# A change to a kernel

A Trainium2 kernel in raw Bass for eight cores. Each change is traced through the code before it is run; then its result is given, and at the end why.

## The inputs

From the reference program:

~~~python
D_MODEL = 1024
BATCH = 16
SEQ = 2048
DEPTH = 2
N_META = 16
POOL_WINDOWS = (2, 4, 8, 16)
POOL_GROUP = 128
POOL_WIDTH = POOL_GROUP * len(POOL_WINDOWS)
N_HEADS = 16
QK_NOPE = 64
QK_ROPE = 32
V_DIM = 64
Q_RANK = 256
KV_RANK = 128
QK_DIM = QK_NOPE + QK_ROPE
ATT_WIDTH = N_HEADS * V_DIM
SM_SCALE = QK_DIM ** -0.5
ROPE_THETA = 10000.0
Q_BLOCK = 128
D_FF = -(-8 * D_MODEL // (3 * 256)) * 256
NORM_EPS = 1e-6
MASK_VALUE = -1e30
IN_SIZES = (POOL_WIDTH, Q_RANK, KV_RANK, QK_ROPE, D_MODEL, D_MODEL)
D_IN = POOL_WIDTH + Q_RANK + KV_RANK + QK_ROPE + 2 * D_MODEL
IN_OFFSETS = (POOL_WIDTH,
              POOL_WIDTH + Q_RANK,
              POOL_WIDTH + Q_RANK + KV_RANK,
              POOL_WIDTH + Q_RANK + KV_RANK + QK_ROPE,
              POOL_WIDTH + Q_RANK + KV_RANK + QK_ROPE + D_MODEL)
kernel_name = "hybrid_pool_mla_gated_block"
def setup_inputs(seed: int = 0) -> dict:
    key = jax.random.key(seed)
    ks = jax.random.split(key, 20)
    def w(k, shape, fan_in):
        return jax.random.normal(k, shape, jnp.float32) * (fan_in ** -0.5)
    def gain(k, shape):
        return 1.0 + 0.05 * jax.random.normal(k, shape, jnp.float32)
    return {
        "x": jax.random.normal(ks[0], (BATCH, SEQ, D_MODEL), jnp.float32),
        "meta_tokens": jax.random.normal(ks[1], (N_META, D_MODEL), jnp.float32),
        "norm_mix_g": gain(ks[2], (DEPTH, D_MODEL)),
        "w_in": w(ks[3], (DEPTH, D_MODEL, D_IN), D_MODEL),
        "pool_w": w(ks[4], (DEPTH, len(POOL_WINDOWS), POOL_GROUP, POOL_GROUP), POOL_GROUP),
        "pool_scale": gain(ks[5], (DEPTH, POOL_WIDTH)),
        "q_norm_g": gain(ks[6], (DEPTH, Q_RANK)),
        "kv_norm_g": gain(ks[7], (DEPTH, KV_RANK)),
        "w_uq": w(ks[8], (DEPTH, Q_RANK, N_HEADS * QK_DIM), Q_RANK),
        "w_ukv": w(ks[9], (DEPTH, KV_RANK, N_HEADS * (QK_NOPE + V_DIM)), KV_RANK),
        "w_pa": w(ks[10], (DEPTH, POOL_WIDTH, D_MODEL), POOL_WIDTH),
        "w_pb": w(ks[11], (DEPTH, ATT_WIDTH, D_MODEL), ATT_WIDTH),
        "w_o": w(ks[12], (DEPTH, D_MODEL, D_MODEL), D_MODEL),
        "norm_ffn_g": gain(ks[13], (DEPTH, D_MODEL)),
        "w_gate": w(ks[14], (DEPTH, D_MODEL, D_FF), D_MODEL),
        "w_up": w(ks[15], (DEPTH, D_MODEL, D_FF), D_MODEL),
        "w_down": w(ks[16], (DEPTH, D_FF, D_MODEL), D_FF),
        "final_norm_g": gain(ks[17], (D_MODEL,)),
    }
~~~

## The kernel

This version passes the check below. Parts that the changes do not touch are left out, as marked.

~~~python
import collections
import numpy as np
from contextlib import ExitStack
import concourse.bass as bass
import concourse.mybir as mybir
from concourse.bass_utils import run_bass_kernel_spmd
F32 = mybir.dt.float32
BF16 = mybir.dt.bfloat16
AF = mybir.ActivationFunctionType
ALU = mybir.AluOpType
D = 1024
KC = 8
NM = 16
SEQ = 2048
L = NM + SEQ
LP = 17 * 128
NS = 2
NCORES = 8
DEPTH = 2
# ... lines 20 to 25 left out
NT_LAYER = 34
TW = 4096
KT = [(128 * i, 128) for i in range(17)]
T512 = [(0, 512), (512, 512), (1024, 512), (1536, 512), (2048, 16)]
QB = [(0, 512), (512, 512), (1024, 512), (1536, 512), (2048, 16)]
VW = 66
BLK = 344
NB = 6
# ... lines 34 to 37 left out
SM_GMIX, SM_GFFN, SM_PSC, SM_QG, SM_KVG, SM_GFIN, SM_N = 0, 8, 16, 20, 22, 23, 31
# ... lines 39 to 41 left out
def blocks_of(t0, n):
    return range(t0 // BLK, (min(t0 + n, L) - 1) // BLK + 1)
PASSES = [(0, (0, 1)), (0, (2, 3, 4)), (1, tuple(range(5))), (2, tuple(range(5))), (3, tuple(range(5)))]
VISITS = [(p, n, hd, qbs) for p, (n, qbs) in enumerate(PASSES) for hd in range(NH)]
def attention_tiles():
    tiles, spans = [], []
    for v, (p, n, hd, qbs) in enumerate(VISITS):
        begin = len(tiles)
        for qb in qbs:
            q0, qn = QB[qb]
            if qn == 16:
                tiles.append((v, qb, None, True, True))
            else:
                nk = (q0 + qn) // 128
                tiles += [(v, qb, ki, ki == 0, ki == nk - 1) for ki in range(nk)]
        spans.append((begin, len(tiles)))
    return tiles, spans
TILES, TILE_SPAN = attention_tiles()
def key_parts(v):
    return (0, 1) if VISITS[v][3] == (0, 1) else (0, 1, 2, 3, 4)
# ... lines 62 to 67 left out
class Plan:
# ... lines 69 to 91 left out
    def count(self):
        self.nth, self.nth_of = {}, {}
        kinds, of = collections.Counter(), collections.Counter()
        for st in self.steps:
            kinds[st[0]] += 1
            of[st[:2]] += 1
            assert st not in self.nth, st
            self.nth[st] = kinds[st[0]]
            self.nth_of[st] = of[st[:2]]
    @staticmethod
    def weight_order():
        order = [(0, TW, ("z", 1, 0, NB - 1, 3)), (3, TW, ("u", 0, 3, 1))]
        for k, (s, l, sp) in enumerate(SPANS):
            base = l * NT_LAYER
            order += [(base + 4 + j, 3072, ("pb", k, j, 1)) for j in range(KC)]
            order += [(base + 12 + i, TW, ("wo", k, 1, 4 * i + 3)) for i in range(2)]
            order += [(base + 14 + i, TW, ("fu", k, 2 * i + 1, 1)) for i in range(FC // 2)]
            order += [(base + 25 + m, FC * 128, ("dn", k, m, 1)) for m in range(KC)]
            if k + 1 < len(SPANS):
                order.append((SPANS[k + 1][1] * NT_LAYER + 3, TW, ("u", k + 1, 3, 1)))
            if l + 1 < DEPTH:
                order.append((base + NT_LAYER, TW, ("z", s, l + 1, 2 * sp + 1, 3)))
        return order
    def place_weights(self):
        ends = [LAT_ENDS, -1, -1]
        self.buffer, self.before, self.turn_of = [0], [None], [1]
# ... lines 118 to 135 left out
    def take(self, idx, name, most=3):
        t = self.taken
        assert self.weights[t][0] == idx, (t, self.weights[t], idx)
        self.taken += 1
        self.ask(t + most)
        assert self.asked > t
        self.tile_of[name] = t
    def emit(self, step):
        assert step not in self.emitted, step
# ... lines 145 to 163 left out
        for cost, st in steps:
# ... lines 165 to 168 left out
        t, cost, st = self.lanes[lane].popleft()
# ... lines 170 to 214 left out
                hold = 0.0
                x = fill[j]
                j += 1
                done_f += x[0]
            x[1]()
            c = x[2] if len(x) > 2 else x[0]
            if c:
                self.passed(c)
    def projections(self, v):
        p, n, hd, qbs = VISITS[v]
# ... lines 225 to 237 stand in the diff
            if i == 1 and len(value_parts(v)) == 1:
                out.append(v_unit(0))
            if i >= 2 and len(value_parts(v)) == 3:
                out.append(v_unit(i - 2))
        return out
    def attention(self, v0, v1, ahead, drain):
        def score(t):
            b = (0, 1, 2, 7)[self.sring % (4 if self.deep else 3)]
            self.sring += 1
            self.in_bank(b, ("score", t))
            self.emit(("score", t))
        def values(t):
            v, qb, ki, first, final = TILES[t]
            hd = VISITS[v][2]
# ... lines 252 to 256 left out
            if final:
                self.emit(("finish", v, qb))
                if hd % 2 == 1:
# ... lines 260 to 269 left out
        def step(t):
            later(t - LAG + 1)
            if t < TILE_SPAN[v1 - 1][1]:
                score(t)
# ... lines 274 to 280 left out
        def tile_cost(t):
            v, qb, ki, first, final = TILES[t]
            return 17 * 27.0 if ki is None else mm_ns(1, 512 - max(0, ki * 128 - QB[qb][0]))
        def value_cost(t):
            v, qb, ki, first, final = TILES[t]
            return 17 * 29.0 if ki is None else 29.0 * (4 - max(0, ki - QB[qb][0] // 128))
        units = []
        for v in range(v0, v1):
            begin, end = TILE_SPAN[v]
# ... lines 290 to 295 left out
            assert not nxt
# ... lines 297 to 311 left out
    def latents(self, s, l, i, split):
# ... lines 313 to 321 left out
        def q_norm():
            if split:
                self.emit(("zsq", s, l, i, 2))
            self.group("qn", s, l, i)
            soon("q", [(590.0, ("cq", s, l, i, j)) for j in range(2)])
        def k_norm():
            self.group("kn", s, l, i)
            soon("k", [(590.0, ("ck", s, l, i)), (2100.0, ("rope", s, l, i))])
# ... lines 330 to 346 left out
    def first_alone(self, count):
        do = self.emit
# ... lines 349 to 369 left out
        do(("wa", 0, 0))
        do(("wa", 1, 1))
# ... lines 372 to 512 left out
    def turn_units(self, k):
        s, l, sp = SPANS[k]
        last = l == DEPTH - 1
        do = self.emit
# ... lines 517 to 535 left out
        u0, t0 = self.latents(s, l + 1, 2 * sp, False)
        u1, t1 = self.latents(s, l + 1, 2 * sp + 1, False)
        return (u[:1] + tile + u[1:3] + nrm[:1] + u[3:4] + nrm[1:] + u[4:] + ready(0) + u0 + t0 + ready(1) + u1 + t1
# ... lines 539 to 566 left out
    def query_blocks(i):
        return [qb for qb, (q0, qn) in enumerate(QB) if q0 < (i + 1) * BLK and q0 + qn > i * BLK]
# ... lines 569 to 617 left out
    def normed(self, e, b):
        return self.nth[("nrm", b, e, KC - 1)]
class Engine:
    def __init__(self, eng):
        self.do = eng
        self.seen = {}
    def wait_ge(self, sem, value):
        if self.seen.get(sem.name, 0) < value:
            self.seen[sem.name] = value
            self.do.wait_ge(sem, value)
def masked(qb, ki):
    return ki is None or ki * 128 >= QB[qb][0]
def build_program():
    nc = bass.Bass("TRN2", target_bir_lowering=False)
    dram = lambda n, s, d, k: nc.dram_tensor(n, s, d, kind=k).ap()
    xT = dram("xT", [NS, D, SEQ], F32, "ExternalInput")
    metaT = dram("metaT", [128, KC * NM], F32, "ExternalInput")
    wst = dram("wst", [DEPTH * NT_LAYER, 128, TW], F32, "ExternalInput")
    smalls_d = dram("smalls", [128, DEPTH * SM_N], F32, "ExternalInput")
    poolw_d = dram("poolw", [DEPTH, 4, 128, 128], F32, "ExternalInput")
    rope_d = dram("rope", [128, L], F32, "ExternalInput")
# ... lines 639 to 641 left out
    hS = dram("hS", [NS, NB, 128, KC * BLK], F32, "Internal")
    nS = dram("nS", [NS * DEPTH, NB, 128, KC * BLK], BF16, "Internal")
    bS = dram("bS", [NS * DEPTH, 128, KC, L], BF16, "Internal")
    fS = dram("fS", [DEPTH, KC, 128, 512], BF16, "Internal")
    P = Plan()
    use, nth, nth_of = P.use, P.nth, P.nth_of
    mask_nth = {}
    for st in P.steps:
        if st[0] == "score" and masked(*TILES[st[1]][1:3]):
            mask_nth[st[1]] = len(mask_nth) + 1
    ffn_order = [st[1:] for st in P.steps if st[0] == "ff"]
# ... lines 653 to 659 stand in the diff
        sems = lambda n, k: [sem("%s%d" % (n, i)) for i in range(k)]
        rope = sbt("rope", [128, L], F32)
        ones = sbt("ones", [128, 128], BF16)
        ident = sbt("ident", [128, 128], BF16)
        meta = sbt("meta", [128, KC * NM], F32)
        meta3 = meta[:, :].rearrange("p (c t) -> p c t", c=KC)
        smalls = sbt("smalls", [128, DEPTH * SM_N], F32)
        invc = sbt("invc", [128, 64], F32)
        WB = [sbt("wb%d" % i, [128, TW], BF16) for i in range(3)]
        WA = [sbt("wa%d" % i, [128, 1536], BF16) for i in range(2)]
        cqn_t = [sbt("cqn%d" % s, [128, 2 * L], BF16) for s in range(NS)]
# ... lines 671 to 677 stand in the diff
        PT = [sbt("pt%d" % i, [128, 512], BF16) for i in range(NPT)]
        rc = [sbt("rc%d" % i, [128, 4], F32) for i in range(2)]
        bp_t = sbt("bp", [128, 17 * 128], BF16)
        bp = bp_t[:, :].rearrange("p (k d) -> p k d", k=17)
        bst = [sbt("bst%d" % i, [128, 512], BF16) for i in range(2)]
        h_t = sbt("h", [128, 2 * KC * BLK], F32)
        h = h_t[:, :].rearrange("p (b c t) -> p b c t", b=2, c=KC)
        hn_t = sbt("hn", [128, 2 * KC * BLK], BF16)
        hn = hn_t[:, :].rearrange("p (b c t) -> p b c t", b=2, c=KC)
        bx_t = sbt("bx", [128, 2 * KC * BLK], BF16)
        bx = bx_t[:, :].rearrange("p (b c t) -> p b c t", b=2, c=KC)
        reg = sbt("act", [128, FC * SPAN], BF16)
# ... lines 690 to 696 left out
        U = reg[:, 32 * BLK:32 * BLK + 4 * UW].rearrange("p (g t) -> p g t", g=4)
        halo = sbt("halo", [128, 64], BF16)
        halo3 = halo[:, :].rearrange("p (g t) -> p g t", g=4)
        wsl = sbt("wsl", [128, 4], F32)
        nx_t = sbt("nx", [128, 2 * KC * BLK], BF16)
        nx = nx_t[:, :].rearrange("p (b c t) -> p b c t", b=2, c=KC)
        rstd = [sbt("rstd%d" % i, [128, BLK], F32) for i in range(2)]
        eab = [sbt("eab%d" % i, [128, 2 * BLK], F32) for i in range(2)]
        sg = [sbt("sg%d" % i, [128, BLK], F32) for i in range(2)]
        zb_t = sbt("zb", [128, 4 * BLK], F32)
        zb = zb_t[:, :].rearrange("p (c t) -> p c t", c=4)
# ... lines 708 to 715 stand in the diff
        h_in, hn_in, bx_in, x_in = sems("h_in", 2), sems("hn_in", 2), sems("bx_in", 2), sems("x_in", 4)
        meta_in, smalls_in, rope_in = sem("meta_in"), sem("smalls_in"), sem("rope_in")
        invc_in, ident_in, poolw_in = sem("invc_in"), sem("ident_in"), sems("poolw_in", DEPTH)
        wpa_in, fold_scaled, fold_stored = sems("wpa_in", DEPTH), sem("fold_scaled"), sems("fold_stored", DEPTH)
        n_stored, h_stored, b_stored = sems("n_stored", 2), sems("h_stored", 2), sems("b_stored", 2)
        init_done, meta_done, kr_done, rc_done = sem("init_done"), sem("meta_done"), sem("kr_done"), sem("rc_done")
        nrm_done, cq_done, ck_done = sem("nrm_done"), sem("cq_done"), sem("ck_done")
        rt_done, rope_done = sem("rt_done"), sem("rope_done")
        halo_done, scan_done, fix_done, pool_done = sem("halo_done"), sem("scan_done"), sem("fix_done"), sem("pool_done")
        merged_done = sem("merged_done")
# ... lines 726 to 729 left out
        def full(name):
            b, u = use[name]
            return ps_full[b], u
        def out(name):
            b, u = use[name]
            return ps_out[b], u
# ... lines 736 to 748 left out
        def q_done(s, l, t0, w):
            return cq_done, nth[("cq", s, l, blocks_of(t0, w)[-1], 1)]
        def kv_done(s, l, t0, w):
            return ck_done, nth[("ck", s, l, blocks_of(t0, w)[-1])]
# ... lines 753 to 758 left out
        def _(eng):
            pe = Engine(eng)
            def chain(o, pairs):
                for i, (a, c) in enumerate(pairs):
                    ins = pe.do.matmul(o, a, c, start=i == 0, stop=i == len(pairs) - 1)
                return ins
            for st in P.steps:
                kind = st[0]
                if st in use:
                    bank, turn = use[st]
                    ps = PS[bank]
                    pe.wait_ge(ps_out[bank], turn - 1)
                if kind in "qkv":
                    _, v, i = st
# ... lines 773 to 816 stand in the diff
                    t = st[1]
                    v, qb, ki, first, final = TILES[t]
                    f = v % 2
                    q0, qn = QB[qb]
                    bank, turn = use[("pv", v, qb)]
                    pt = PT[t % NPT]
                    if first:
                        pe.wait_ge(ps_out[bank], turn - 1)
                    if masked(qb, ki):
                        pe.wait_ge(mask_done, mask_nth[t])
                    else:
                        pe.wait_ge(*out(("score", t)))
                    if ki is None:
                        pe.wait_ge(*out(("v", v, 2)))
                        for i in range(17):
                            kn = KT[i][1]
                            ins = pe.do.matmul(PS[bank][0:16, 0:65], pt[0:kn, i * 16:(i + 1) * 16], Vh[f][0:kn, i, 0:65],
                                               start=i == 0, stop=i == 16)
                    else:
                        if ki % 8 == 0:
                            pe.wait_ge(*out(("v", v, ki // 8)))
                        s0 = max(0, ki - q0 // 128)
                        for u in range(s0, 4):
                            ins = pe.do.matmul(PS[bank][:, u * 65:(u + 1) * 65], pt[:, (u - s0) * 128:(u - s0 + 1) * 128],
                                               Vh[f][:, ki, 0:65], start=first and u == s0, stop=final and u == 3)
                    if final:
                        ins.then_inc(ps_full[bank], 1)
                elif kind == "turn":
# ... lines 845 to 847 left out
                    if qb == 4:
                        ins = pe.do.matmul(ps[:, 0:16], bp[0:16, 16, :], ident[0:16, 0:16], start=True, stop=True)
                    else:
                        for u in range(4):
                            ins = pe.do.matmul(ps[:, u * 128:(u + 1) * 128], bp[:, qb * 4 + u, :], ident[:, :],
                                               start=True, stop=True)
                    ins.then_inc(ps_full[bank], 1)
                elif kind == "sum":
                    _, e, b = st
                    pe.wait_ge(init_done, 1)
                    pe.wait_ge(sq_done, nth[("sq", b, e, KC - 1)])
                    chain(ps[:, :BLK], [(ones[:, :], nx[:, b, m, :]) for m in range(KC)]).then_inc(ps_full[bank], 1)
                elif kind == "z":
# ... lines 861 to 865 left out
                    chain(ps[:, :BLK], [(wv[:, c, j * 128:(j + 1) * 128], nx[:, i % 2, c, :])
                                        for c in range(KC)]).then_inc(ps_full[bank], 1)
                elif kind == "qn":
                    _, s, l, i = st
                    if ("zsq", s, l, i, 1) in nth:
                        pe.wait_ge(zsq_done, nth[("zsq", s, l, i, 1)])
# ... lines 872 to 874 left out
                    chain(ps[:, :BLK], [(ones[:, :], sqq[0][:, :]), (ones[:, :], sqq[1][:, :])]).then_inc(ps_full[bank], 1)
                elif kind == "kn":
                    _, s, l, i = st
                    if ("zsq", s, l, i, 2) in nth:
                        pe.wait_ge(zsq_done, nth[("zsq", s, l, i, 2)])
                    else:
                        pe.wait_ge(*out(("z", s, l, i, 2)))
                    chain(ps[:, :BLK], [(ones[:, :], sqq[2][:, :])]).then_inc(ps_full[bank], 1)
                elif kind == "u":
# ... lines 884 to 888 left out
                    chain(ps[:, :BLK], [(wv[:, c, g * 128:(g + 1) * 128], hn[:, b, c, :])
                                        for c in range(KC)]).then_inc(ps_full[bank], 1)
                elif kind == "fold":
# ... lines 892 to 894 left out
                    chain(ps[:, :], [(poolw[:, l, g, :], wpa[l][:, g, half * 512:(half + 1) * 512])]).then_inc(ps_full[bank], 1)
                elif kind in ("ga", "gb", "pa", "pb"):
# ... lines 897 to 899 left out
                    if kind in ("ga", "gb"):
                        wv = wt[:, 0:2048].rearrange("p (w k c) -> p w k c", w=2, k=8)[:, 0 if kind == "ga" else 1]
                        pe.wait_ge(hn_in[b], 16 * nth_of[("ld_n", b, k)])
                        ins = chain(ps[:, :BLK], [(wv[:, c, :], hn[:, b, c, :]) for c in range(8)])
                    elif kind == "pa":
                        wv = wt[:, 3072:3584].rearrange("p (k c) -> p k c", k=4)
                        pe.wait_ge(pool_done, nth[("pool", k, 3)])
                        ins = chain(ps[:, :BLK], [(wv[:, c, :], yT[:, c, b * BLK:(b + 1) * BLK]) for c in range(4)])
                    else:
                        wv = wt[:, 2048:3072].rearrange("p (k c) -> p k c", k=8)
                        pe.wait_ge(bx_in[b], 16 * nth_of[("ld_b", b, k)])
                        ins = chain(ps[:, :BLK], [(wv[:, c, :], bx[:, b, c, :]) for c in range(8)])
                    ins.then_inc(ps_full[bank], 1)
                elif kind == "wo":
# ... lines 914 to 917 left out
                    pe.wait_ge(merged_done, nth[("pb", k, KC - 1, b)])
                    chain(ps[:, :BLK], [(wv[:, c, m % 4 * 128:(m % 4 + 1) * 128], merged[:, c, b * BLK:(b + 1) * BLK])
                                        for c in range(KC)]).then_inc(ps_full[bank], 1)
                elif kind in ("fg", "fu"):
# ... lines 922 to 926 left out
                    chain(ps[:, :BLK], [(wv[:, i, :], hn[:, b, i, :]) for i in range(KC)]).then_inc(ps_full[bank], 1)
                elif kind == "dn":
# ... lines 929 to 933 left out
                    chain(ps[:, :BLK], [(wv[:, c, :], actT[:, c, b * BLK:(b + 1) * BLK])
                                        for c in range(FC)]).then_inc(ps_full[bank], 1)
        @block.scalar
        def _(eng):
            act = Engine(eng)
            stored = [0, 0]
            def fn(o, i, f, **kw):
                return act.do.activation(out=o, in_=i, func=f, **kw)
            for st in P.steps:
# ... lines 943 to 945 left out
                    ps = PS[bank]
                if kind == "st_n":
                    stored[st[1]] += 1
                elif kind == "score":
                    t = st[1]
                    v, qb, ki, first, final = TILES[t]
                    cols = 272 if ki is None else QB[qb][1] - max(0, ki * 128 - QB[qb][0])
                    act.wait_ge(*full(st))
                    fn(PT[t % NPT][:, :cols], ps[:, :cols], AF.Exp, scale=SM_SCALE).then_inc(ps_out[bank], 1)
                elif kind == "k" and on_act(st):
# ... lines 956 to 962 stand in the diff
                    act.wait_ge(*full(st))
                    fn(Vh[v % 2][:, 8 * i:8 * i + cnt, 0:64], ps[:, :cnt * 64].rearrange("p (k d) -> p k d", k=cnt),
                       AF.Copy).then_inc(ps_out[bank], 1)
                elif kind == "turn" and on_act(st):
                    _, r, v, qb = st
                    qn = QB[qb][1]
                    act.wait_ge(b_stored[r], 16 * (nth_of[st] - 1))
                    act.wait_ge(*full(st))
                    fn(bst[r][:, :qn], ps[:, :qn], AF.Copy).then_inc(ps_out[bank], 1)
                elif kind == "sq":
# ... lines 973 to 977 left out
                    else:
# ... lines 979 to 984 left out
                            act.wait_ge(h_in[b], 16 * nth_of[("ld_m", b, s, i)])
                        if i >= 2:
                            act.wait_ge(*full(("z", s, 0, i - 2, 3)))
                        elif s == 1:
                            act.wait_ge(*full(("z", 0, 0, NB - 2 + i, 3)))
                    act.wait_ge(n_stored[b], 16 * stored[b])
                    fn(nx[:, b, m, :], h[:, b, m, :], AF.Square).then_inc(sq_done, 1)
                elif kind in ("sum", "qn", "kn"):
                    if kind == "sum":
                        r, n, done = rstd[st[2]], D, rstd_done
# ... lines 995 to 1000 stand in the diff
                elif kind == "z":
                    _, s, l, i, j = st
                    if j < 3 and ("zsq", s, l, i, 0) not in nth:
                        act.wait_ge(*((cq_done, nth[("cq", s, l, i, 0)] - 1) if j < 2 else (ck_done, nth[("ck", s, l, i)] - 1)))
                        act.wait_ge(*full(st))
                        fn(zb[:, j, :], ps[:, :BLK], AF.Copy)
                        fn(sqq[j][:, :], ps[:, :BLK], AF.Square).then_inc(ps_out[bank], 1)
                elif kind == "zsq":
                    _, s, l, i, j = st
                    act.wait_ge(*out(("z", s, l, i, j)))
                    fn(sqq[j][:, :], zb[:, j, :], AF.Square).then_inc(zsq_done, 1)
                elif kind == "u":
                    _, k, g, b = st
                    if k:
                        act.wait_ge(pool_done, nth[("pool", k - 1, g)])
                    act.wait_ge(*full(st))
                    lo = 16 + b * BLK
                    fn(U[:, g, lo:lo + BLK], ps[:, :BLK], AF.Copy).then_inc(ps_out[bank], 1)
                elif kind in ("ga", "gb"):
                    _, k, j, b = st
                    s, l, sp = SPANS[k]
                    if j:
                        act.wait_ge(merged_done, nth[("pb", k, j - 1, b)])
                    else:
                        if k:
                            act.wait_ge(merged_done, nth[("pb", k - 1, KC - 1, b)])
                        if b == 0 and wsum_of(k) == 1:
                            act.wait_ge(pool_done, nth[("pool", k, 3)])
                    act.wait_ge(*full(st))
                    o = 0 if kind == "ga" else BLK
                    fn(eab[b][:, o:o + BLK], ps[:, :BLK], AF.Tanh, scale=0.5).then_inc(ps_out[bank], 1)
                elif kind == "ft":
                    _, k, c, b = st
                    z = nth[("ff", k, c, b)] - 1
                    if z >= 2:
                        act.wait_ge(*out(("fu",) + ffn_order[z - 2]))
                    act.wait_ge(*full(("fg", k, c, b)))
                    fn(sg[z % 2][:, :], PS[use[("fg", k, c, b)][0]][:, :BLK], AF.Tanh, scale=0.5).then_inc(ft_done, 1)
        @block.vector
        def _(eng):
            dve = Engine(eng)
            def tt(o, a, c, op):
                return dve.do.tensor_tensor(out=o, in0=a, in1=c, op=op)
            def stt(o, a, s, c, op0, op1):
                return dve.do.scalar_tensor_tensor(out=o, in0=a, scalar=s, in1=c, op0=op0, op1=op1)
# ... lines 1046 to 1054 stand in the diff
                kind = st[0]
                if st in use:
                    bank, turn = use[st]
                    ps = PS[bank]
                if kind == "ld_x":
                    c = st[1]
                    dve.wait_ge(meta_in, 16)
                    copy(h[:, 0, c:c + 2, 0:NM], meta3[:, c:c + 2, :]).then_inc(meta_done, 1)
                elif kind == "meta":
                    _, b, k = st
                    if k == "lat":
                        dve.wait_ge(nrm_done, P.normed(("mix", 0, NB - 2), 0))
                    else:
                        dve.wait_ge(*h_loaded(k, 0))
                    copy(h[:, 0, :, 0:NM], meta3).then_inc(meta_done, 1)
                elif kind == "kr":
                    v = st[1]
                    p, n, hd, qbs = VISITS[v]
# ... lines 1073 to 1081 stand in the diff
                    dve.wait_ge(rope_in, 16)
                    dve.wait_ge(*full(st))
                    copy(QhT[v % 2][0:64, t0:t0 + w], ps[0:64, :w])
                    tt(QhT[v % 2][64:128, t0:t0 + w], ps[64:128, :w], rope[64:128, t0:t0 + w],
                       ALU.mult).then_inc(ps_out[bank], 1)
                elif kind == "k" and not on_act(st):
# ... lines 1088 to 1094 stand in the diff
                    dve.wait_ge(*full(st))
                    copy(Vh[v % 2][:, 8 * i:8 * i + cnt, 0:64],
                         ps[:, :cnt * 64].rearrange("p (k d) -> p k d", k=cnt)).then_inc(ps_out[bank], 1)
                elif kind == "turn" and not on_act(st):
                    _, r, v, qb = st
                    qn = QB[qb][1]
                    dve.wait_ge(b_stored[r], 16 * (nth_of[st] - 1))
                    dve.wait_ge(*full(st))
                    copy(bst[r][:, :qn], ps[:, :qn]).then_inc(ps_out[bank], 1)
                elif kind == "finish":
                    _, v, qb = st
# ... lines 1106 to 1108 left out
                    dve.wait_ge(*full(("pv", v, qb)))
                    if qb == 4:
                        dve.do.reciprocal(out=rc[r][0:16, 0:1], in_=PS[bank][0:16, 64:65]).then_inc(rc_done, 1)
                        dve.wait_ge(rc_done, nth[st])
                        ins = dve.do.tensor_scalar(out=bp[0:16, 16, o:o + 64], in0=PS[bank][0:16, 0:64],
                                                   scalar1=rc[r][0:16, 0:1], scalar2=None, op0=ALU.mult)
                    else:
                        v = PS[bank][:, 0:260].rearrange("p (u d) -> p u d", u=4)
                        dve.do.reciprocal(out=rc[r][:, :], in_=v[:, :, 64]).then_inc(rc_done, 1)
                        dve.wait_ge(rc_done, nth[st])
                        ins = tt(bp[:, qb * 4:qb * 4 + 4, o:o + 64], v[:, :, 0:64],
                                 rc[r][:, :].unsqueeze(2).broadcast_to([128, 4, 64]), ALU.mult)
                    ins.then_inc(ps_out[bank], 1)
                elif kind == "nrm":
                    _, b, e, c = st
                    if e[0] == "mix":
                        dst, g = nx, sm(0, SM_GMIX + c)
                    elif e[0] == "ffn":
                        dst, g = hn, sm(SPANS[e[1]][1], SM_GFFN + c)
                    else:
                        l = SPANS[e[1]][1]
                        dst, g = (h, sm(l, SM_GFIN + c)) if l == DEPTH - 1 else (nx, sm(l + 1, SM_GMIX + c))
                    dve.wait_ge(smalls_in, 16)
                    dve.wait_ge(rstd_done, nth[("sum", e, b)])
                    stt(dst[:, b, c, :], h[:, b, c, :], g, rstd[b][:, :], ALU.mult, ALU.mult).then_inc(nrm_done, 1)
                elif kind == "z":
                    _, s, l, i, j = st
                    if j == 3:
                        dve.wait_ge(*full(st))
                        copy(zb[0:64, 3, :], ps[0:64, :BLK]).then_inc(ps_out[bank], 1)
                    elif ("zsq", s, l, i, 0) in nth:
                        dve.wait_ge(*full(st))
                        copy(zb[:, j, :], ps[:, :BLK]).then_inc(ps_out[bank], 1)
                elif kind == "cq":
                    _, s, l, i, j = st
                    dve.wait_ge(rq_done, nth[("qn", s, l, i)])
                    stt(cqn[s][:, j, i * BLK:(i + 1) * BLK], zb[:, j, :], sm(l, SM_QG + j), rq[:, :],
                        ALU.mult, ALU.mult).then_inc(cq_done, 1)
                elif kind == "ck":
                    _, s, l, i = st
                    dve.wait_ge(rk_done, nth[("kn", s, l, i)])
                    stt(ckvn[s][:, i * BLK:(i + 1) * BLK], zb[:, 2, :], sm(l, SM_KVG), rk[:, :],
                        ALU.mult, ALU.mult).then_inc(ck_done, 1)
                elif kind == "rope":
                    _, s, l, i = st
# ... lines 1154 to 1159 stand in the diff
                    tt(kr[64 * s:64 * s + 32, t0:t0 + BLK], rt[0], rt[1], ALU.add)
                    tt(kr[64 * s + 32:64 * s + 64, t0:t0 + BLK], rt[0], rt[1], ALU.add).then_inc(rope_done, 1)
                elif kind == "halo":
                    k = st[1]
                    if k:
                        dve.wait_ge(*full(("dn", k - 1, KC - 1, 1)))
                    if SPANS[k][2] == 0:
                        for g in range(4):
                            dve.do.memset(U[:, g, 0:16], 0.0)
                        dve.do.memset(wsl[:, :], 0.0).then_inc(halo_done, 1)
                    else:
                        for g in range(4):
                            ins = copy(U[:, g, 0:16], halo3[:, g, :])
                        ins.then_inc(halo_done, 1)
                elif kind == "scan":
# ... lines 1175 to 1177 left out
                    dve.wait_ge(pool_done, nth[("pool", k, g)] - 1)
# ... lines 1179 to 1182 left out
                elif kind == "pool":
                    _, k, g = st
                    ws, wnd = wsum[wsum_of(k)], POOL_W[g]
                    dve.wait_ge(scan_done, nth[("scan", k, g)])
                    copy(wsl[:, g:g + 1], ws[:, SPAN - 1:SPAN])
# ... lines 1188 to 1191 left out
                    copy(halo3[:, g, :], U[:, g, UW - 16:UW])
                    stt(yT[:, g, :], ws, 1.0 / wnd, U[:, g, 16:UW], ALU.mult, ALU.subtract).then_inc(pool_done, 1)
                elif kind == "fold_w":
# ... lines 1195 to 1197 left out
                    for g in range(4):
                        ins = dve.do.tensor_scalar(out=poolw[:, l, g, :], in0=poolw[:, l, g, :], scalar1=sm(l, SM_PSC + g),
                                                   scalar2=None, op0=ALU.mult)
                    ins.then_inc(fold_scaled, 1)
                elif kind == "fold":
                    _, l, g, half = st
                    dve.wait_ge(*full(st))
                    copy(folded[l][:, 4 * half:4 * half + 4, g, :],
                         ps[:, :].rearrange("p (j n) -> p j n", j=4)).then_inc(ps_out[bank], 1)
                elif kind == "pa":
                    _, k, j, b = st
                    dve.wait_ge(*out(("ga", k, j, b)))
                    dve.wait_ge(*full(st))
                    stt(eab[b][:, 0:BLK], eab[b][:, 0:BLK], 1.0, ps[:, :BLK], ALU.add, ALU.mult).then_inc(ps_out[bank], 1)
                elif kind == "pb":
                    _, k, j, b = st
                    dve.wait_ge(*out(("gb", k, j, b)))
                    dve.wait_ge(*full(st))
                    stt(eab[b][:, BLK:], eab[b][:, BLK:], 1.0, ps[:, :BLK], ALU.add, ALU.mult).then_inc(ps_out[bank], 1)
# ... lines 1217 to 1221 left out
                elif kind == "wo":
                    _, k, b, m = st
                    dve.wait_ge(*h_loaded(k, b))
                    if ("meta", 0, k) in nth:
                        dve.wait_ge(meta_done, 4 + nth[("meta", 0, k)])
                    dve.wait_ge(*full(st))
                    stt(h[:, b, m, :], ps[:, :BLK], 0.5, h[:, b, m, :], ALU.mult, ALU.add).then_inc(ps_out[bank], 1)
                elif kind == "fp":
                    _, k, c, b = st
                    z = nth[("ff", k, c, b)] - 1
                    bank, turn = use[("fg", k, c, b)]
                    dve.wait_ge(ft_done, nth[("ft", k, c, b)])
                    stt(sg[z % 2][:, :], sg[z % 2][:, :], 1.0, PS[bank][:, :BLK], ALU.add, ALU.mult).then_inc(ps_out[bank], 1)
                elif kind == "ff":
                    _, k, c, b = st
                    z = nth[st] - 1
                    bank, turn = use[("fu", k, c, b)]
                    dve.wait_ge(*full(("fu", k, c, b)))
                    dve.wait_ge(*out(("fg", k, c, b)))
                    tt(actT[:, c, b * BLK:(b + 1) * BLK], sg[z % 2][:, :], PS[bank][:, :BLK],
                       ALU.mult).then_inc(ps_out[bank], 1)
                elif kind == "dn":
                    _, k, m, b = st
                    dve.wait_ge(*full(st))
                    stt(h[:, b, m, :], ps[:, :BLK], 0.5, h[:, b, m, :], ALU.mult, ALU.add).then_inc(ps_out[bank], 1)
        @block.gpsimd
        def _(eng):
            pool = Engine(eng)
            for st in P.steps:
# ... lines 1251 to 1253 left out
                elif kind == "w":
                    _, i, t = st
                    idx, w, _ = P.weights[t]
                    if P.before[t] is not None:
                        pool.wait_ge(*full(P.weights[P.before[t]][2]))
                    pool.do.dma_start(out=WB[i][:, :w], in_=wst[idx, :, :w]).then_inc(w_in[i], 16)
# ... lines 1260 to 1263 left out
                elif kind == "wa":
                    _, i, g = st
                    p, n, hd, qbs = VISITS[4 * g]
# ... lines 1267 to 1269 left out
                    elif g >= 2:
                        pool.wait_ge(*full(final_projection(4 * (g - 2) + 3)))
                    t = g % 4
                    pool.do.dma_start(out=WA[i][:, :], in_=wst[l * NT_LAYER + 1 + t // 2, :, t % 2 * 1536:(t % 2 + 1) * 1536]
# ... lines 1274 to 1276 left out
                elif kind == "fold_ld":
                    for l in range(DEPTH):
                        pool.do.dma_start(out=poolw[:, l], in_=poolw_d[l].rearrange("g d c -> d g c")).then_inc(poolw_in[l], 16)
                    for l in range(DEPTH):
                        pool.do.dma_start(out=(hn_t, bx_t)[l][:, 0:TW], in_=wst[l * NT_LAYER + 33]).then_inc(wpa_in[l], 16)
                elif kind == "score":
                    t = st[1]
                    v, qb, ki, first, final = TILES[t]
                    if masked(qb, ki):
                        m0, mw = (256, 16) if ki is None else (0, 128)
                        ap = PT[t % NPT][:, m0:m0 + mw]
                        pool.wait_ge(*out(st))
                        pool.do.affine_select(out=ap, in_=ap, pattern=[[1, mw]], compare_op=ALU.is_ge, fill=0.0, base=0,
                                              channel_multiplier=-1).then_inc(mask_done, 1)
        @block.sync
        def _(eng):
            sp_ = Engine(eng)
            def load_x(b, s, i):
                lo, hi = block_cols(i)
                xs = xT[s].rearrange("(c p) t -> p c t", p=128)
                return sp_.do.dma_start(out=h[:, b, :, lo - i * BLK:], in_=xs[:, :, lo - NM:hi - NM])
            sp_.do.dma_start(out=meta[:, :], in_=metaT).then_inc(meta_in, 16)
            for st in P.steps:
                kind = st[0]
                if kind == "consts":
                    if st[1] == 0:
                        sp_.do.dma_start(out=smalls[:, :], in_=smalls_d).then_inc(smalls_in, 16)
                    elif st[1] == 1:
                        sp_.do.dma_start(out=rope[:, :], in_=rope_d).then_inc(rope_in, 16)
# ... lines 1306 to 1328 left out
                elif kind == "ld_n":
# ... lines 1330 to 1332 left out
                    if k:
                        sp_.wait_ge(*full(("fu", k - 1, FC - 1, b)))
                    else:
                        sp_.wait_ge(*full(("fold", 0, 3, 1)))
                    sp_.do.dma_start(out=hn_t[:, b * KC * BLK:(b + 1) * KC * BLK], in_=nS[l * NS + s, 2 * sp + b]).then_inc(hn_in[b], 16)
                elif kind == "ld_b":
# ... lines 1339 to 1344 left out
                    if k:
                        sp_.wait_ge(*full(("pb", k - 1, KC - 1, b)))
                    else:
                        sp_.wait_ge(*full(("fold", 1, 3, 1)))
# ... lines 1349 to 1358 left out
                elif kind == "st_o":
# ... lines 1360 to 1362 left out
                    lo, hi = block_cols(i)
                    os_ = outT[s].rearrange("(c p) t -> p c t", p=128)
                    sp_.wait_ge(nrm_done, P.normed(("out", k, b), b))
                    sp_.do.dma_start(out=os_[:, :, lo - NM:hi - NM], in_=h[:, b, :, lo - i * BLK:]).then_inc(h_stored[b], 16)
# ... lines 1367 to 1371 left out
                elif kind == "turn":
                    _, r, v, qb = st
                    n, c = VISITS[v][1], VISITS[v][2] // 2
                    q0, qn = QB[qb]
                    sp_.wait_ge(*out(st))
                    sp_.do.dma_start(out=bS[n, :, c, q0:q0 + qn], in_=bst[r][:, :qn]).then_inc(b_stored[r], 16)
# ... lines 1378 to 1380 left out
def _ktile(W, cols):
    K = W.shape[0]
    kc = K // 128
    return W[:, cols].reshape(kc, 128, len(cols)).transpose(1, 0, 2).reshape(128, kc * len(cols))
def _pack_weights(w_in, w_uq, w_ukv, w_pa, w_pb, w_o, w_gate, w_up, w_down):
    wst = np.zeros((DEPTH * NT_LAYER, 128, TW), np.float32)
    ar = np.arange
    for l in range(DEPTH):
        base = l * NT_LAYER
        kr = 896 + ar(32)
        kr_sw = 896 + (ar(32) + 16) % 32
        lat_cols = np.concatenate([512 + ar(256), 768 + ar(128), kr, kr_sw])
        wlat = np.zeros((D, 512), np.float32)
        wlat[:, :448] = w_in[l][:, lat_cols]
        wst[base + 0, :, :] = _ktile(wlat, ar(512))
        for t in range(2):
# ... lines 1397 to 1406 stand in the diff
            wst[base + 4 + j, :, 0:1024] = _ktile(w_in[l], 928 + c)
            wst[base + 4 + j, :, 1024:2048] = _ktile(w_in[l], 1952 + c)
            wst[base + 4 + j, :, 2048:3072] = _ktile(w_pb[l], c)
        wst[base + 33, :, :] = _ktile(w_pa[l], ar(1024))
        for half in range(2):
            wst[base + 12 + half] = _ktile(w_o[l], half * 512 + ar(512))
        for i in range(FC // 2):
            for cc in range(2):
                c = (2 * i + cc) * 128 + ar(128)
                wst[base + 14 + i, :, (2 * cc) * 1024:(2 * cc + 1) * 1024] = _ktile(w_gate[l], c)
                wst[base + 14 + i, :, (2 * cc + 1) * 1024:(2 * cc + 2) * 1024] = _ktile(w_up[l], c)
        for m in range(8):
            wst[base + 25 + m, :, :FC * 128] = _ktile(w_down[l], m * 128 + ar(128))
    return wst
def _consts():
    inv = (1.0 / (np.float32(10000.0) ** (np.arange(0, 32, 2, dtype=np.float32) / np.float32(32)))).astype(np.float32)
    ang = (np.arange(L, dtype=np.float32)[:, None] * inv[None, :]).astype(np.float32)
# ... lines 1424 to 1427 left out
    rope = np.concatenate([cos2, sin2, cos2, sin2], 0).astype(np.float32)
# ... lines 1429 to 1431 left out
    return rope, invc
_CACHE = {}
def kernel(x, meta_tokens, norm_mix_g, w_in, pool_w, pool_scale, q_norm_g, kv_norm_g, w_uq, w_ukv,
# ... lines 1435 to 1440 left out
    wst = _pack_weights(f(w_in), f(w_uq), f(w_ukv), f(w_pa), f(w_pb), f(w_o), f(w_gate), f(w_up), f(w_down))
# ... lines 1442 to 1451 left out
    rope, invc = _consts()
# ... lines 1453 to 1455 left out
    for c in range(NCORES):
        xs = np.ascontiguousarray(x[NS * c:NS * (c + 1)].transpose(0, 2, 1))
        in_maps.append({"xT": xs, "metaT": metaT, "wst": wst, "smalls": smalls, "poolw": poolw,
                        "rope": rope, "invc": invc, "ident": np.eye(128, dtype=np.float32)})
# ... lines 1460 to 1464 left out
~~~

## The check

Each version is built for the chip and then run in the instruction-level simulator with its race detector on. The run must end, and the outputs must be finite and agree with the reference within bounds. A version can fail by a data race, a semaphore race, a deadlock, NaN or inf, wrong values, a read of memory that it has not written, or a refusal by the build. The simulator fills memory that was never written with NaN and refuses most reads of bytes that still belong to an earlier tile.

## Change 1, to the kernel above

~~~diff
--- before.py
+++ after.py
@@ -225,13 +225,13 @@
         def begin():
             if v % 4 == 0 and v and v // 4 + 1 < len(VISITS) // 4:
                 self.emit(("wa", (v // 4 + 1) % 2, v // 4 + 1))
-            if hd < 2:
+            if hd < 3:
                 self.emit(("kr", v))
         def v_unit(vg):
             return (8 * 29.0 if vg < 2 else 29.0, lambda: self.group("v", v, vg))
         out = [(0.0, begin)]
         for i, (t0, w) in enumerate(T512):
-            if i in key_parts(v):
+            if v % 2 == 0 and i in key_parts(v):
                 out.append((mm_ns(1, w), lambda i=i: self.group("k", v, i)))
             if i in qbs:
                 out.append((mm_ns(2, w), lambda i=i: self.group("q", v, i)))
@@ -653,7 +653,8 @@
     order = {st: i for i, st in enumerate(P.steps)}
     for v in range(2, len(VISITS)):
         assert order[("values", TILE_SPAN[v - 2][1] - 1)] < order[("v", v, 0)]
-        assert order[("score", TILE_SPAN[v - 2][1] - 1)] < order[("k", v, 0)]
+        if v % 2 == 0:
+            assert order[("score", TILE_SPAN[v - 2][1] - 1)] < order[("k", v, 0)]
     with ExitStack() as st_:
         sbt = lambda n, s, d: st_.enter_context(nc.sbuf_tensor("sb_" + n, s, d))
         sem = lambda n: st_.enter_context(nc.semaphore(n))
@@ -671,7 +672,7 @@
         cqn = [t[:, :].rearrange("p (c t) -> p c t", c=2) for t in cqn_t]
         ckvn = [sbt("ckvn%d" % s, [128, LP], BF16) for s in range(NS)]
         kr = sbt("kr", [128, L], BF16)
-        KhT = [sbt("kh%d" % i, [128, LP], BF16) for i in range(2)]
+        KhT = [sbt("kh%d" % i, [128, LP], BF16) for i in range(3)]
         QhT = [sbt("qh%d" % i, [128, L], BF16) for i in range(2)]
         Vh_t = [sbt("vh%d" % i, [128, 17 * VW], BF16) for i in range(2)]
         Vh = [t[:, :].rearrange("p (k d) -> p k d", k=17) for t in Vh_t]
@@ -708,8 +709,7 @@
         wsum = [zb_t[:, 0:SPAN], eab[0][:, :]]
         sqq = [sbt("sqq%d" % i, [128, BLK], BF16) for i in range(3)]
         rq, rk = sg
-        rt_t = sbt("rt", [32, 2 * BLK], F32)
-        rt = [rt_t[:, i * BLK:(i + 1) * BLK] for i in range(2)]
+        rt = [zb[0:32, 3, :], rq[0:32, :]]
         PS = [st_.enter_context(nc.psum_tensor("ps%d" % i, [128, 512], F32)) for i in range(8)]
         ps_full, ps_out = sems("ps_full", 8), sems("ps_out", 8)
         w_in, wa_in = sems("w_in", 3), sems("wa_in", 2)
@@ -773,44 +773,44 @@
                     p, n, hd, qbs = VISITS[v]
                     s, l = attn(n)
                     g = v // 4
-                    wa, off = WA[g % 2], hd % 4 * 384
+                    wa, pair, odd = WA[g % 2], hd % 4 // 2 * 768, hd % 2
                     pe.wait_ge(wa_in[g % 2], 16 * (g // 2 + 1))
                 if kind == "q":
                     t0, w = T512[i]
                     pe.wait_ge(*q_done(s, l, t0, w))
-                    chain(ps[:, :w], [(wa[:, off + c * 128:off + (c + 1) * 128], cqn[s][:, c, t0:t0 + w])
+                    chain(ps[:, :w], [(wa[:, pair + odd * 256 + c * 128:pair + odd * 256 + (c + 1) * 128], cqn[s][:, c, t0:t0 + w])
                                       for c in range(2)]).then_inc(ps_full[bank], 1)
                 elif kind == "k":
                     t0, w = T512[i]
                     pe.wait_ge(*kv_done(s, l, t0, w))
-                    chain(ps[:, :w], [(wa[:, off + 256:off + 384], ckvn[s][:, t0:t0 + w])]).then_inc(ps_full[bank], 1)
+                    chain(ps[:, :w], [(wa[:, pair + 512:pair + 640], ckvn[s][:, t0:t0 + w])]).then_inc(ps_full[bank], 1)
                 elif kind == "v":
                     kts = KT[8 * i:8 * i + 8]
                     pe.wait_ge(init_done, 1)
                     pe.wait_ge(*kv_done(s, l, kts[0][0], len(kts) * 128))
                     for j, (k0, kn) in enumerate(kts):
-                        ins = pe.do.matmul(ps[:kn, j * 64:(j + 1) * 64], ckvn[s][:, k0:k0 + kn], wa[:, off + 320:off + 384],
+                        ins = pe.do.matmul(ps[:kn, j * 64:(j + 1) * 64], ckvn[s][:, k0:k0 + kn], wa[:, pair + 640 + odd * 64:pair + 704 + odd * 64],
                                            start=True, stop=True)
                     ins.then_inc(ps_full[bank], 1)
                 elif kind == "score":
                     v, qb, ki, first, final = TILES[st[1]]
-                    f = v % 2
+                    f, f3 = v % 2, v % 3
                     q0, qn = QB[qb]
                     if ("kr", v) in nth:
                         pe.wait_ge(kr_done, nth[("kr", v)])
                     if first:
                         pe.wait_ge(*out(("q", v, qb)))
                     if ki is None:
-                        pe.wait_ge(*out(("k", v, 4)))
+                        pe.wait_ge(*out(("k", v - v % 2, 4)))
                         for i in range(17):
-                            ins = pe.do.matmul(ps[:, i * 16:(i + 1) * 16], KhT[f][:, i * 128:(i + 1) * 128],
+                            ins = pe.do.matmul(ps[:, i * 16:(i + 1) * 16], KhT[f3][:, i * 128:(i + 1) * 128],
                                                QhT[f][:, q0:q0 + 16], start=True, stop=True)
                     else:
                         if ki % 4 == 0:
-                            pe.wait_ge(*out(("k", v, ki // 4)))
+                            pe.wait_ge(*out(("k", v - v % 2, ki // 4)))
                         k0 = ki * 128
                         c0 = max(0, k0 - q0)
-                        ins = pe.do.matmul(ps[:, :qn - c0], KhT[f][:, k0:k0 + 128], QhT[f][:, q0 + c0:q0 + qn],
+                        ins = pe.do.matmul(ps[:, :qn - c0], KhT[f3][:, k0:k0 + 128], QhT[f][:, q0 + c0:q0 + qn],
                                            start=True, stop=True)
                     ins.then_inc(ps_full[bank], 1)
                 elif kind == "values":
@@ -956,7 +956,8 @@
                     _, v, i = st
                     t0, w = T512[i]
                     act.wait_ge(*full(st))
-                    fn(KhT[v % 2][0:64, t0:t0 + w], ps[0:64, :w], AF.Copy).then_inc(ps_out[bank], 1)
+                    fn(KhT[v % 3][0:64, t0:t0 + w], ps[0:64, :w], AF.Copy)
+                    fn(KhT[(v + 1) % 3][0:64, t0:t0 + w], ps[64:128, :w], AF.Copy).then_inc(ps_out[bank], 1)
                 elif kind == "v" and on_act(st):
                     _, v, i = st
                     cnt = len(KT[8 * i:8 * i + 8])
@@ -995,6 +996,8 @@
                     else:
                         r, n, done = (rq, 256, rq_done) if kind == "qn" else (rk, 128, rk_done)
                     act.wait_ge(*full(st))
+                    if kind == "qn":
+                        act.wait_ge(rope_done, nth[("rope",) + st[1:]] - 1)
                     fn(r[:, :], ps[:, :BLK], AF.Ln, scale=1.0 / n, bias=EPS).then_inc(ps_out[bank], 1)
                     act.wait_ge(*out(st))
                     fn(r[:, :], r[:, :], AF.Exp, scale=-0.5).then_inc(done, 1)
@@ -1046,9 +1049,10 @@
             def copy(o, a):
                 return dve.do.tensor_copy(out=o, in_=a)
             dve.do.memset(ones[:, :], 1.0)
+            for i in range(3):
+                dve.do.memset(KhT[i][:, L:LP], 0.0)
             for i in range(2):
                 dve.do.memset(Vh[i][:, :, 64:VW], 1.0)
-                dve.do.memset(KhT[i][:, L:LP], 0.0)
                 ins = dve.do.memset(ckvn[i][:, L:LP], 0.0)
             ins.then_inc(init_done, 1)
             for st in P.steps:
@@ -1073,9 +1077,9 @@
                     s, l = attn(n)
                     lo, hi = (0, 3 * BLK) if p == 0 else (3 * BLK, L) if p == 1 else (0, L)
                     if p > 1:
-                        dve.wait_ge(*full(("score", TILE_SPAN[v - 2][1] - 1)))
+                        dve.wait_ge(*full(("score", TILE_SPAN[v - 3][1] - 1)))
                     dve.wait_ge(rope_done, nth[("rope", s, l, (hi - 1) // BLK)])
-                    copy(KhT[v % 2][64:128, lo:hi], kr[64 * s:64 * s + 64, lo:hi]).then_inc(kr_done, 1)
+                    copy(KhT[v % 3][64:128, lo:hi], kr[64 * s:64 * s + 64, lo:hi]).then_inc(kr_done, 1)
                 elif kind == "q":
                     _, v, i = st
                     t0, w = T512[i]
@@ -1088,7 +1092,8 @@
                     _, v, i = st
                     t0, w = T512[i]
                     dve.wait_ge(*full(st))
-                    copy(KhT[v % 2][0:64, t0:t0 + w], ps[0:64, :w]).then_inc(ps_out[bank], 1)
+                    copy(KhT[v % 3][0:64, t0:t0 + w], ps[0:64, :w])
+                    copy(KhT[(v + 1) % 3][0:64, t0:t0 + w], ps[64:128, :w]).then_inc(ps_out[bank], 1)
                 elif kind == "v" and not on_act(st):
                     _, v, i = st
                     cnt = len(KT[8 * i:8 * i + 8])
@@ -1154,6 +1159,7 @@
                     t0 = i * BLK
                     dve.wait_ge(rope_in, 16)
                     dve.wait_ge(*out(("z", s, l, i, 3)))
+                    dve.wait_ge(cq_done, nth[("cq", s, l, i, 1)])
                     tt(rt[0], zb[0:32, 3, :], rope[0:32, t0:t0 + BLK], ALU.mult)
                     tt(rt[1], zb[32:64, 3, :], rope[32:64, t0:t0 + BLK], ALU.mult).then_inc(rt_done, 1)
                     dve.wait_ge(rt_done, nth[st])
@@ -1397,10 +1403,10 @@
             for hh in range(8):
                 h = t * 8 + hh
                 qc = np.concatenate([h * 96 + ar(64), h * 96 + 64 + ar(32), h * 96 + 64 + (ar(32) + 16) % 32])
-                o = hh * 384
-                wst[base + 1 + t, :, o:o + 256] = _ktile(w_uq[l], qc)
-                wst[base + 1 + t, :, o + 256:o + 320] = w_ukv[l][:, h * 128 + ar(64)]
-                wst[base + 1 + t, :, o + 320:o + 384] = w_ukv[l][:, h * 128 + 64 + ar(64)]
+                o, odd = hh // 2 * 768, hh % 2
+                wst[base + 1 + t, :, o + odd * 256:o + odd * 256 + 256] = _ktile(w_uq[l], qc)
+                wst[base + 1 + t, :, o + 512 + odd * 64:o + 576 + odd * 64] = w_ukv[l][:, h * 128 + ar(64)]
+                wst[base + 1 + t, :, o + 640 + odd * 64:o + 704 + odd * 64] = w_ukv[l][:, h * 128 + 64 + ar(64)]
         wst[base + 3, :, :] = _ktile(w_in[l], ar(512))
         for j in range(8):
             c = j * 128 + ar(128)
~~~

### Trace

**Step 1. Hunks in order.**
- `projections`: `kr` for `hd < 3`; `k` groups only for even v.
- Build assertion: last score of v-2 before `("k", v, 0)`, even v only.
- `KhT`: two buffers become three, 4352 B each.
- `rt`: its own 2752 B go; it becomes `zb[0:32, 3, :]` and `rq[0:32, :]`, where `rq` is `sg[0]`.
- PE: offsets in `WA` by pair; scores read `KhT[v % 3]` and wait on `("k", v - v % 2, ...)`.
- ScalarE `k`: two copies, rows 0:64 and 64:128 of the bank, into two `KhT`.
- ScalarE `qn`: new wait on `rope_done`.
- VectorE init: memset of three `KhT` tails.
- VectorE `kr`: waits for the last score of v-3, writes `KhT[v % 3]`.
- VectorE `k`: the same pair of copies.
- VectorE `rope`: new wait on `cq_done`.
- `_pack_weights`: 768-column pair layout.

**Step 2. Do packing and reading agree?**
Head hh writes at `o = hh // 2 * 768`: q at `o + odd*256`, K at `o + 512 + odd*64`, V at `o + 640 + odd*64`. For hh = 5, o = 1536 and q sits at 1792..2047, K at 2112..2175, V at 2240..2303.

`wa` copies `t % 2 * 1536` onward, so heads 4..7 of a tile start at 1536. In `WA`, hd = 5 has pair 0 and odd 1: q at 256..511, K pair at 512..639, V at 704..767. Adding 1536 gives the packed places. For hh = 7 the pair base is 2304, and in `WA` it is 768; V ends at 1536, the tile's end. The K operand of 128 columns yields rows 0:64 for the even head and 64:128 for the odd one. The layouts match.

**Step 3. Can a K write hit a buffer still being read?**
For even v the writes go to `v % 3` and `(v + 1) % 3`. For v = 2 these are 2 and 0; visit 0 last read 0, visit 1 reads 1. For v = 16: 1 and 2, last read by visits 13 and 14, while 15 reads 0. For v = 78: 0 and 1, last read by 75 and 76, while 77 reads 2.

So the newest reader to be finished is v-2. The retained assertion puts its last score before `("k", v, 0)` in PE order. The Trainium skill's TensorE page says matmuls start and complete in program order, and both copies first take `wait_ge(*full(st))` on the k matmul. This wait closes the write after read.

**Step 4. Do odd visits see their K?**
The second copy alone carries `then_inc(ps_out[bank], 1)`, one increment per use as before. Both copies are on one queue: ScalarE and VectorE queues are strict FIFO, and the increment is at the later copy. Does the first copy finish by then? The copies have similar shape and the first was issued earlier; the score reader waits on the second. The form has the same shape as the `q` pair `copy(QhT...)` then `tt(...).then_inc`, though the Trainium skill gives no explicit completion rule for two ScalarE writes beyond FIFO. An in-order engine finishes the first first.

Visit 17 waits for `("k", 16, ki // 4)`. Passes have 16 visits, so a pair never crosses a pass and `key_parts` agrees inside it. Every named k step exists: for visit 1 of pass 0, parts 0 and 1; ki reaches 7, and 7 // 4 = 1. Any q block of 16 columns asks part 4, which passes with it have.

Is reading PSUM partitions 64:128 into SBUF 0:64 legal? Both starts are quadrant starts, one input only; the printed `kr` copy also changes partitions by 64. Bank contention is absent: one engine reads after the matmul.

**Step 5. The rotary rows 64:128 of three buffers.**
Pass 0: `kr` 0, 1, 2 fill buffers 0, 1, 2, columns 0..1031; reads reach 1023. Visit 3 uses buffer 0, already filled. Pass 1: 16, 17, 18 fill buffers 1, 2, 0 from column 1032 without a wait on a score; pass-0 scores read only below 1024, so bytes are disjoint. Visit 19 uses buffer 1, filled at 16.

Pass 2: 32 writes buffer 2, last read by 29; 33 writes 0, last read by 30; 34 writes 1, last read by 31. The wait names exactly `TILE_SPAN[v - 3][1] - 1`. PE waits `kr_done` for 34 because `("kr", 34)` is in `nth`. Columns L..LP are memset in all three before `init_done`, so the 17-tile read at column 2048 finds zeros.

**Step 6. Dropped k groups and `final_projection`.**
The `wa` wait names visit `4 * (g - 2) + 3`, which is odd and has no k now. The definition is left out. In `projections` the last group appended is a v group in either case (after i = 1, or at i = 4), so a sensible definition still names an existing step.

**Step 7. `rt` inside `zb` slot 3 and `rq`.**
`tt(rt[0], zb[0:32, 3, :], ...)` works in place; the second reads rows 32:64 untouched by it and writes `rq[0:32]`. Its inputs both start at partition 32; the additions take both inputs from partition 0. Quadrants match. `rt_done` is awaited before the adds.

Is `zb` slot 3 shared? `wsum[0]` covers `0:SPAN`, two slots of 344, not slot 3. The next `z` j = 3 copy is on VectorE behind the rope.

`rq` is read by `cq` j = 0, 1; the new `cq_done` wait holds the write until both are over. The next writer, ScalarE `qn`, now waits for `nth[rope] - 1`, i.e. every earlier rope, incremented at the last add. The FFN writes `sg[0]` by `ft`; that follows `fg`, which follows `nrm` and `wo` on VectorE, behind the latents of the turn before.

**Step 8. Can the new waits lock?**
If a rope preceded its own `cq` 1 in VectorE order, it would wait on itself for ever. `q_norm` queues two 590 ns items, while `k_norm` queues `ck` before `rope`; rope also needs z 3, the last z. The lane code is left out, as is the order of `first_alone`. For `qn(i)`, VectorE would need to require ScalarE work behind `qn(i)` before `rope(i-1)`. But z 3 of block i overwrites slot 3 and so already needs rope(i-1) earlier. Nothing printed shows an inversion.

**Step 9. Space.**
Growth is 4352 - 2752 = 1600 B. The printed tiles sum to 206112 B plus 1024 per `PT` buffer. `NPT` is left out, so the total cannot be formed; up to six buffers stay below about 208 KiB.

**Step 10. Weighing.**
No fault is certain. The remaining risks are step order in the left-out lane code (a hang) and space. The riskiest new access is the rope's write into `rq`; `dve.wait_ge(cq_done, ...)` and the `rope_done` wait in `qn` close it on both sides. The three-buffer rotation closes through the assertion and the `full` wait. The forecast is a pass.

Verdict before the run: it passes the check (chance of passing: 82 in 100).

### Result

The version failed with a data race.

~~~text
RaceCondition: Single-core race (core 0)
WRITE(sb_zb) without proper synchronization with prior op READ(sb_zb) which is DVE instruction #36, but this WRITE is only synchronized with DVE instructions through #34.
Prior Instruction I-56506 : DVE TensorTensor out=[dt.bfloat16@sb_kr_set+66048:[[2064, 32], [1, 344]]] in=[dt.float32@sb_zb_set+1032:[[1376, 32], [1, 344]], dt.float32@sb_sg0_set:[[344, 32], [1, 344]]] op=AluOpType.add  update:S[rope_done]++1
Current Instruction I-56508 : DVE TensorCopy out=[dt.float32@sb_zb_set+1032:[[1376, 64], [1, 344]]] in=[dt.float32@ps5_set:[[512, 64], [1, 344]]]  update:S[ps_out5]++1
~~~

## Trying a fix

The prior instruction, `I-56506`, is DVE #36: the second rotary addition, which carries `rope_done` and reads `sb_zb` at 1032 = 3 * 344, hence slot 3. The current one, `I-56508`, is the `z` j = 3 copy from bank 5 over the same slot. Its ordering reaches only DVE #34. The two additions follow the `rt_done` wait, so #34 is likely the second product. Before the change the additions read the separate `rt_t`, and the `rt_done` wait covered every reader of slot 3. `rt = [zb[0:32, 3, :], rq[0:32, :]]` set the race off by adding two later readers. Step 7 relied on queue order alone. A repair can make the copy wait for every earlier `rope_done`; placed there, it keeps the alias. `rq` already has that wait in `qn`, and the rope's write into it is behind `cq_done`.

~~~diff
--- before.py
+++ after.py
@@ -1140,4 +1140,5 @@
                     _, s, l, i, j = st
                     if j == 3:
+                        dve.wait_ge(rope_done, nth[("rope", s, l, i)] - 1)
                         dve.wait_ge(*full(st))
                         copy(zb[0:64, 3, :], ps[0:64, :BLK]).then_inc(ps_out[bank], 1)
~~~

The count names all ropes before this block's own, and each increments once, at its second addition, so both readers of slot 3 are finished before the copy. Those ropes must already stand earlier in VectorE order, or slot 3 would have been lost even before the change; a deadlock is therefore unlikely. No space is added. What remains is a hidden second fault, above all in the reuse of `sg[0]` by `ft` or in the three-buffer rotation; both looked ordered when recounted. Chance of passing: 86 in 100.

The patched version passed the check.

The run confirms that the added wait removes the race and that no second fault fails the check; the patched version was not run on a chip. The patch cures the fault and keeps the shared `rt`. The forecast's "both looked ordered when recounted" rested partly on left-out lines, since the step order of `ft` is not printed. The printed code shows no other place to mend.

## Why change 1 failed

The rule comes from the race report: issue order on VectorE does not by itself order a read before a later write. A wait or an explicit drain must cover the reader's completion. `dve.wait_ge(*full(st))` covers the matmul that fills the bank, and says nothing of the last additions. Before the change, slot 3 was read only by the two products, which the `rt_done` wait covers.

Harm on a chip is unsettled: the Trainium skill's PSUM page calls the VectorE queue strict FIFO, and its VectorE page reports stale data between two VectorE instructions with no semaphore only for a read after a write.

The trace in hindsight. Step 7 reached the place and closed it wrongly: "The next `z` j = 3 copy is on VectorE behind the rope." Being behind on the queue was taken as completion. Step 8's sentence "z 3 of block i overwrites slot 3 and so already needs rope(i-1) earlier" holds as an order of steps, which is all that its argument about a lock uses. Step 8 did not ask which wait turns that order into completion.

Listing the waits in the `rope` branch after its last addition and those in the `z` branch ahead of the j = 3 copy would have shown none on `rope_done`. The new wait that step 7 cites stands on ScalarE, in `qn`. It protects `rq`; it does not delay the VectorE copy.

The old code also showed the contrast. `rt_t` was rewritten only after `dve.wait_ge(*out(("z", s, l, i, 3)))`, a wait on a VectorE instruction later than the earlier additions. Slot 3 is rewritten by that very copy, ahead of the wait. Step 10 then called the write into `rq` the riskiest new access and left slot 3 out. The growth in step 9 and the rotation of step 3 recount correctly.

To carry over. When a scratch tile is folded into another buffer, list every writer of that buffer that can come after the scratch's last reader. For each, find a semaphore wait or an explicit drain that covers this reader, even when both are on VectorE. The wait may be on the reader itself or on a later instruction that stands for it, as the old wait for the `z` j = 3 copy did for `rt_t`.
